# A change to a kernel

A Trainium2 kernel in raw Bass. Each change is traced through the code before it is run; then its result is given, and at the end why.

## The inputs

From the reference program:

~~~python
D_MODEL = 1024
BATCH = 1
SEQ = 256
DEPTH = 2
CHUNK = 64
Q_BLOCK = 128
EPS = 1e-6
ML_HEADS = 4
ML_HD = 256
ML_W = ML_HEADS * ML_HD
ML_CONV = 4
GLA_HEADS = 4
GLA_DK = 64
GLA_DV = 128
GLA_WK = GLA_HEADS * GLA_DK
GLA_W = GLA_HEADS * GLA_DV
GLA_RANK = 16
GLA_TAU = 16.0
DSA_HEADS = 4
DSA_HD = 128
DSA_W = DSA_HEADS * DSA_HD
IDX_HEADS = 8
IDX_DIM = 64
TOPK_MAX = 256
REL_BUCKETS = 32
REL_MAX_DIST = 128
D_MIX = ML_W + GLA_W + DSA_W
COLUMN_LAYOUT = (
    ('ml_q', ML_W), ('ml_k', ML_W), ('ml_v', ML_W), ('ml_o', ML_W), ('ml_z', ML_W),
    ('ml_i', ML_HEADS), ('ml_f', ML_HEADS),
    ('gla_q', GLA_WK), ('gla_k', GLA_WK), ('gla_v', GLA_W), ('gla_a', GLA_RANK), ('gla_r', GLA_W),
    ('dsa_q', DSA_W), ('dsa_k', DSA_W), ('dsa_v', DSA_W), ('dsa_z', DSA_W),
    ('idx_q', IDX_HEADS * IDX_DIM), ('idx_k', IDX_DIM), ('idx_w', IDX_HEADS),
)
N_IN = sum(width for _, width in COLUMN_LAYOUT)
DEPTH_2 = 1
D_FF = 2816
A_HEADS = 8
A_HEAD_DIM = 64
def setup_inputs(seed=0):
    out = dict(first_inputs(seed))
    for name, value in second_inputs(seed + 1).items():
        if name != "x":
            out[name + "_2"] = value
    return out
def setup_inputs(seed=0):
    import zlib
    import numpy as np
    out = dict(_drawn_inputs(seed))
    spreads = {}
    factors = {'ml_conv_b': 6.504,
     'ml_b_i': 64.0,
     'ml_norm_g': 4.247,
     'gla_b_a': 8.0,
     'gla_norm_g': 6.184,
     'dsa_q_g': 8.0,
     'dsa_k_g': 8.0,
     'rel_bias': 3.843,
     'ffn1_norm_2': 3.202,
     'mix_norm_2': 3.166,
     'gmlp_ln_g_2': 8.0,
     'gmlp_ln_b_2': 51.002,
     'gmlp_b_s_2': 4.285,
     'b_gate_2': 8.0,
     'ffn2_norm_2': 3.488}
    for name, (base, spread) in spreads.items():
        noise = np.random.default_rng([zlib.crc32(name.encode()), seed]).standard_normal(out[name].shape)
        drawn = base * np.exp(spread * noise) if base else spread * noise
        out[name] = jnp.asarray(drawn.astype(out[name].dtype))
    for name, factor in factors.items():
        out[name] = (out[name] * factor).astype(out[name].dtype)
    return out
~~~

## The kernel

This version passes the check below. Parts that the changes do not touch are left out, as marked.

~~~python
from contextlib import ExitStack
import numpy as np
import concourse.bass as bass
from concourse import mybir
F32 = mybir.dt.float32
F32R = mybir.dt.float32r
I32 = mybir.dt.int32
ALU = mybir.AluOpType
ACT = mybir.ActivationFunctionType
AX_X = mybir.AxisListType.X
P = 128
D = 1024
T = 256
KT = D // P
LAYERS = 2
EPS = 1e-6
RAW = 5
RING = 5
SLOT = 1024
R_IK, R_IQ, R_DQ, R_DK, R_GQ, R_GK, R_GV, R_DV = 1, 2, 6, 8, 10, 12, 14, 16
R_MQ, R_MV, R_DZ, R_GR, R_MO, R_MZ, R_END = 18, 34, 38, 42, 46, 54, 62
DQ_SLOT = 6
MQ_SLOT = 26
GATED = R_END - R_DZ
IN_SLOTS, OUT_SLOTS = 74, 16
EARLY, M_EARLY = 6, 8
# ... lines 27 to 29 left out
FFN_TILES = 2816 // P
FFN_SLOTS = 3 * FFN_TILES
MIX_IN_SLOTS, GATE_SLOTS, BRANCH_SLOTS, MIX_OUT_SLOTS = 20, 16, 8, 8
# ... lines 33 to 35 left out
MIX_OUT_AT = BRANCH_AT + BRANCH_SLOTS
FFN2_AT = MIX_OUT_AT + MIX_OUT_SLOTS
# ... lines 38 to 72 left out
C_ID, C_ONE, C_TRI = 0, P, 2 * P
# ... lines 74 to 78 left out
YS = 4
V_G, V_MG, V_GG, V_DQ, V_DK, V_GAINS = 0, 8, 16, 20, 21, 22
V_CW, V_CB, V_GB, V_BI, V_BF, V_WA = 22, 86, 102, 104, 105, 106
V_END = V_WA + 256
U_F1, U_MIX, U_F2, U_FIN, U_GAINS, U_B = 0, 8, 16, 24, 32, 32
U_END = U_B + 16
# ... lines 85 to 89 left out
N_UPDATES = 4
FINAL = LAYERS + 3
# ... lines 92 to 99 left out
def build(nc, d, out):
    ctx = ExitStack()
    with ctx:
# ... lines 103 to 107 left out
        ring = sb("ring", [P, RING, 2, SLOT], F32R)
# ... lines 109 to 112 left out
        gains2 = sb("gains2", [P, U_END])
# ... lines 114 to 117 left out
        ys = sb("ys", [P, YS, 2, T], F32R)
        var = sb("var", [P, 1024])
        rms = sb("rms", [P, 1024])
        iw = sb("iw", [P, 2, 8])
# ... lines 122 to 135 left out
        gs = sb("gs", [P, 3, 512])
# ... lines 137 to 146 left out
        wa = rden[:, :]
        tiny = sb("tiny", [P, 1])
        y = sb("y", [P, 16, T])
        xn = y[:, 0:8, :]
        rows = mq[:, 6, :]
        scaled = ex[:, 2:4, :]
        sqs = y[:, 8:16, :].rearrange("p a t -> p (a t)")
# ... lines 154 to 174 left out
        ps = [ctx.enter_context(nc.psum_tensor(f"ps{b}", [P, 512], F32)) for b in range(8)]
        var_ps, rms_ps = ps[7][:, 0:T], ps[7][:, T:2 * T]
# ... lines 177 to 183 left out
        bias_rows = nc.dram_tensor("bias_rows", [4, P, HOT], F32)
        ident = const[:, C_ID:C_ID + P]
        ones = const[:, C_ONE:C_ONE + P]
# ... lines 187 to 193 stand in the diff
        conv_out conv_e mqk_in ms mp mnum num_ev den den_sq hsq hssq hvar hrms
        sum_out x_new ffn_e ffn_h a_ps a_max a_e a_p a_T a_T_ev a_pv a_pv_ev
        at_done wT_in wT_cut ln_in ge_t ge_e ge_done ln_v ln_r vln sg sg_done mo_e merged stored""".split()
        S = {n: sem(n) for n in names}
# ... lines 198 to 200 left out
        def both(r):
            return r.rearrange("p (o t) -> p o t", o=1).broadcast_to((P, 2, T))
        block = ctx.enter_context(nc.Block())
        @block.sync
        def _(sp):
            def fetch(g, slot):
                p = g % LAYER_SLOTS
                if g < FFN1_AT and DQ_SLOT <= p < DQ_SLOT + 8:
                    first, q = slot - (p - DQ_SLOT) % 4, (p - DQ_SLOT) % 4
# ... lines 210 to 212 left out
                else:
                    sp.dma_start(raw[:, g % RAW, :], d["w"][slot]).then_inc(slot_in[g % RAW], 16)
            sp.dma_start(par[:, V_G:V_MG], d["par"][0][:, V_G:V_MG]).then_inc(S["g_in"], 16)
            fetch(0, 0)
            sp.dma_start(x[:, 4:KT, :], d["x"][:, 4:KT, :]).then_inc(x_in[1], 16)
            for g in range(1, RAW):
                fetch(g, g)
            sp.dma_start(const[:, C_LEV:], d["const"][:, C_LEV:]).then_inc(S["rest_in"], 16)
            sp.dma_start(par2[:], d["par2"]).then_inc(S["par2_in"], 16)
            def load_forget_weights(it):
                if it:
                    sp.wait_ge(S["gl_ps"], it)
                sp.dma_start(wa[64:80, :], d["par"][it][0:16, V_WA:V_END]).then_inc(S["wa_in"], 16)
            sp.wait_ge(S["pads"], 3)
# ... lines 227 to 235 left out
            def load_bias(it):
                sp.wait_ge(S["bias_out"], 16)
                sp.wait_ge(S["dvar"], it * 2 + 1)
                for u, (h0, nh, n, first) in enumerate(((0, 4, P, T - 1), (0, 2, T, P - 1), (2, 2, T, P - 1))):
                    src = bass.AP(bias_rows, h0 * P * HOT + first, [[HOT - 1, P], [P * HOT, nh], [1, n]])
                    sp.dma_start(biasm[:, u, :].rearrange("p (h n) -> p h n", h=nh), src)\
                        .then_inc(S["bias_in"], 16)
            for g in range(RAW, TOTAL_SLOTS):
                if g in (BIAS_AT, LAYER_SLOTS + BIAS_AT):
                    load_bias(g // LAYER_SLOTS)
                if g == LAYER_SLOTS:
# ... lines 247 to 259 stand in the diff
        def _(pool):
            step = Steps(pool, S["pool_steps"])
            def split(p, reg=0, per=0):
                g = p + RING
                if not on_vector(p):
                    pool.wait_ge(S["hi"], reg * per + (g + 1))
                    for a in range(0, SLOT, SLOT // 2):
                        part = slice(a, a + SLOT // 2)
                        last = pool.tensor_tensor(ring[:, g % RING, 1, part], raw[:, g % RAW, part],
                                                  ring[:, g % RING, 0, part].bitcast(F32), ALU.subtract)
# ... lines 270 to 275 left out
            pool.memset(wa[:], 0.0).then_inc(S["pads"], 1)
# ... lines 277 to 287 left out
            for it in range(LAYERS):
                def decay_mask(h):
                    pool.wait_ge(S["dec_e"], it * 4 + h + 1)
                    pool.tensor_tensor(dec[:, h, 0:P], dec[:, h, 0:P], tri, ALU.mult)
                    pool.tensor_tensor(dec[:, h, 2 * P:3 * P], dec[:, h, 2 * P:3 * P], tri,
                                       ALU.mult).then_inc(S["dec_m"], 1)
                def level_keys(lv):
# ... lines 295 to 298 left out
                    def first(ap):
# ... lines 300 to 317 left out
            def ffn(at):
                for p in range(at, at + FFN_SLOTS):
                    if p + RING < TOTAL_SLOTS:
                        split(p)
            ffn(FFN1_AT)
            pool.wait_ge(S["par2_in"], 16)
            wT = dec[:, :, :].rearrange("p a n -> p (a n)")[:, 0:1024].rearrange("p (g i) -> p g i", g=8)
            for p in range(MIX_AT, FFN2_AT):
                split(p)
                g = p - MIX_AT - 14
                if g == 0:
                    pool.wait_ge(S["wT_in"], 16)
# ... lines 330 to 338 stand in the diff
        def _(act):
            step = Steps(act, S["act_steps"])
            act.dma_start(x[:, 0:4, :], d["x"][:, 0:4, :]).then_inc(x_in[0], 16)
# ... lines 342 to 347 left out
            def inverse_root(n, v, r, ready, count, done):
                act.wait_ge(ready, count)
                step(act.activation(r, v, ACT.Ln))
                act.activation(r, r, ACT.Exp, scale=-0.5).then_inc(done, 1)
# ... lines 352 to 354 left out
            def split(p, reg=0, per=0):
                g = p + RING
                if p >= 0:
# ... lines 358 to 367 stand in the diff
                for k in ks:
                    if n is None:
                        act.wait_ge(x_in[k // 4], 16)
                    else:
                        act.wait_ge(S["x_new"], n * N_UPDATES + (k // 2 + 1))
                    act.activation(xs[:, k, 0, :], x[:, k, :], ACT.Identity, scale=g[:, col + k:col + k + 1])\
                        .then_inc(S["u_hi"], 1)
            def factor(n):
                inverse_root(n, var_ps, rms[:, 0:T], S["var0"], n + 1, S["rms0"])
            def norm(n, g, col, used):
                for k in range(KT):
                    act.wait_ge(S["x_f"], n * (KT // 2) + (k // 2 + 1))
                    if k < KT - 1:
                        act.wait_ge(S["xs_free"], n * (KT - 1) + (k + 1))
                    else:
                        act.wait_ge(S["slots_used"], used)
                    act.activation(xs[:, k, 0, :], xn_ps(k), ACT.Identity, scale=g[:, col + k:col + k + 1])\
                        .then_inc(S["x_hi"], 1)
# ... lines 386 to 395 left out
            for h in range(4):
                act.wait_ge(S["bias_ps"], h + 1)
                act.activation(relu4[:, h, :], ps[4 + h][:, 0:HOT], ACT.Copy, scale=-1.0).then_inc(S["bias_sb"], 1)
# ... lines 399 to 402 left out
            for it in range(LAYERS):
                act.wait_ge(S["par_in"], it * 16 + 16)
                def row_results():
                    act.wait_ge(S["early"], it * EARLY + 1)
# ... lines 407 to 412 left out
                def evacuate(r):
# ... lines 414 to 425 left out
                    elif r < R_MV:
# ... lines 427 to 429 left out
                        ins = act.activation(ca[:, m % 2, :], src[:, 0:T], ACT.Identity,
                                             scale=par[:, V_CW + 4 * m + 3:V_CW + 4 * m + 4],
# ... lines 432 to 437 left out
                    else:
                        m = r - R_DZ
                        if R_MO <= r < R_MZ:
                            dst = src[:, T:2 * T]
                        else:
                            dst = ex[:, m % 4, :]
                            if m >= 4:
                                act.wait_ge(S["gated"], it * GATED + m - 3)
                        ins = act.activation(dst, src[:, 0:T], ACT.Tanh, scale=0.5)
                    ins.then_inc(S["evac"], 1)
                def gate_softplus():
                    act.wait_ge(S["gatef"], it + 1)
                    step(act.activation(gate[0:4, G_E, :], gate[0:4, G_E, :], ACT.Exp, scale=-1.0))
                    act.activation(gate[0:4, G_E, :], gate[0:4, G_E, :], ACT.Ln, bias=1.0).then_inc(S["gateln"], 1)
# ... lines 452 to 454 left out
                        bank = ps[4 + 2 * (p % 2) + e]
                        act.activation(bank[:, 0:384], bank[:, 0:384], ACT.Relu).then_inc(S["idx_relu"], 1)
# ... lines 457 to 463 stand in the diff
                    act.wait_ge(S["gl_abs"], it + 1)
                    step(act.activation(gs[:, 1, :], gs[:, 1, :], ACT.Exp, scale=-1.0))
                    act.activation(gs[:, 1, :], gs[:, 1, :], ACT.Ln, bias=1.0).then_inc(S["gl_ln"], 1)
                def decay_top(h):
                    act.wait_ge(S["rows"], it * 4 + h + 1)
                    act.activation(emr[:, h, :], ps[6 + h % 2][:, T:2 * T], ACT.Exp, scale=-1.0).then_inc(S["emr_in"], 1)
                def decay(h):
                    act.wait_ge(S["dec_d"], it * 4 + h + 1)
                    act.activation(dec[:, h, :], dec[:, h, :], ACT.Exp, scale=-1.0).then_inc(S["dec_e"], 1)
                def level_exp(lv):
# ... lines 474 to 477 left out
                    dst = gs[:, 2, :].rearrange("p (m n) -> p m n", n=n)
# ... lines 479 to 482 left out
                def across():
                    act.wait_ge(S["lev_ps"], it * (LEVELS + 1) + LEVELS + 1)
                    for e in range(2):
                        act.activation(gax[:, e, :, :].rearrange("p a t -> p (a t)"), ps[6 + e][:, 0:T],
                                       ACT.Copy).then_inc(S["levx_ev"], 1)
                def dsa_square(w, tt):
                    if w:
                        act.wait_ge(S["evac"], it * R_END + R_DK + tt + 1)
# ... lines 491 to 498 left out
                def dsa_across(w, c):
                    act.wait_ge(S["tokT"], it * 4 + 2 * w + c + 1)
                    dst = dqk[:, 4 * w + 2 * c:4 * w + 2 * c + 2, :].rearrange("p a t -> p (a t)")
# ... lines 502 to 624 left out
            act.wait_ge(S["x_new"], (LAYERS + 1) * N_UPDATES)
# ... lines 626 to 628 left out
            def ffn(at, n, h_done, last):
                def gate_tanh(f):
                    act.wait_ge(S["ffn_t"], h_done + f + 1)
                    act.activation(ex[:, f % 2, :], ex[:, 2 + f % 2, :], ACT.Tanh, scale=0.5)\
                        .then_inc(S["ffn_e"], 1)
                def product_hi(f):
                    act.wait_ge(S["ffn_h"], h_done + f + 1)
                    act.activation(ys[:, f % YS, 0, :], ca[:, f % 2, :], ACT.Copy).then_inc(S["y_hi"], 1)
                def next_split(p):
                    if p + RING < TOTAL_SLOTS:
                        split(p)
                def tile(f):
                    p = at + 4 + 3 * (f - 2)
                    gate_tanh(f)
                    next_split(p)
                    product_hi(f)
                    next_split(p + 1)
                    if p + 2 < at + FFN_SLOTS - 2:
                        next_split(p + 2)
                log_and_exp()
                split(at)
                factor(n)
                act.preload_act_table(ACT.Tanh)
                split(at + 1)
                gate_tanh(0)
                gate_tanh(1)
                split(at + 2)
                product_hi(0)
                split(at + 3)
                product_hi(1)
                for f in range(2, FFN_TILES):
                    tile(f)
# ... lines 661 to 668 stand in the diff
            def m_evacuate(r):
                done = MIX_AT + (r + 1 if r < 8 else 12 if r < 10 else 16 if r < 12 else r + 5)
                act.wait_ge(S["slots_used"], done)
                src = ps[r % 4]
                if r < 10:
                    ins = act.activation(dv[:, r - 8, :], src[:, :], ACT.Copy)
                elif r < 12:
                    ins = act.activation(gv[:, r - 10, :], src[:, :], ACT.Copy)
                elif r < 16:
                    ins = act.activation(y[:, r - 12, :], src[:, 0:T], ACT.Copy)
                else:
                    c, dst = r - 16, mq if r < 24 else dqk
# ... lines 681 to 689 left out
            def turned(h):
# ... lines 691 to 693 left out
                act.activation(pml[:, h % 2, :], ps[7][:, 0:384], ACT.Copy).then_inc(S["a_T_ev"], 1)
# ... lines 695 to 698 left out
            def gelu_tanh(c):
                act.wait_ge(S["ge_t"], c + 1)
                act.activation(gs[:, c % 2, :], gs[:, c % 2, :], ACT.Tanh, scale=GELU_B).then_inc(S["ge_e"], 1)
            def branch_hi(k):
                if k < 4:
                    act.wait_ge(S["a_pv_ev"], k + 1)
                else:
                    act.wait_ge(S["sg_done"], k - 3)
                    act.wait_ge(S["xs_free"], (LAYERS + 1) * (KT - 1) + k - 3)
# ... lines 708 to 726 left out
            for r in range(M_EARLY):
                act.wait_ge(S["early"], LAYERS * EARLY + r + 1)
                act.sem_inc(S["evac"], 1)
# ... lines 730 to 738 left out
            def merged(n):
                act.wait_ge(S["merged"], n + 1)
                if n >= YS:
                    act.wait_ge(S["slots_used"], MIX_OUT_AT + n - YS + 1)
                act.activation(ys[:, n % YS, 0, :], mq[:, n, :], ACT.Copy).then_inc(S["y_hi"], 1)
# ... lines 744 to 746 left out
            for n in range(YS):
                merged(n)
            split(BRANCH_AT + KT - 1)
            for n in range(KT):
                if n < KT - 1:
                    split(MIX_OUT_AT + n)
                if n + YS < KT:
                    merged(n + YS)
            early(4, par2, U_F2)
            squares(4)
# ... lines 757 to 766 stand in the diff
            tt, ts, stt = dve.tensor_tensor, dve.tensor_scalar, dve.scalar_tensor_tensor
            def flat(ap):
                return ap.rearrange("p a t -> p (a t)")
            def refine(v, r):
                step(tt(v, v, r, ALU.mult))
                step(tt(v, v, r, ALU.mult))
                step(stt(r, v, -3.0, r, ALU.add, ALU.mult))
            def mean_square(dst, src, n, done):
                ts(dst, src, 1.0 / n, EPS, ALU.mult, ALU.add).then_inc(done, 1)
            def split(p, reg=0, per=0):
                g = p + RING
# ... lines 778 to 781 left out
            def early_lo(n, g, col, first=False, ks=range(KT)):
                for k in ks:
                    dve.wait_ge(S["u_hi"], n * KT + (k + 1))
                    if first and k % 2 == 0:
                        dve.wait_ge(x_in[k // 4], 16)
                        dve.sem_inc(S["x_new"], 1)
                    stt(xs[:, k, 1, :], x[:, k, :], g[:, col + k:col + k + 1], xs[:, k, 0, :].bitcast(F32),
                        ALU.mult, ALU.subtract).then_inc(S["u_lo"], 1)
            def add_squares(n):
                for b in range(1, 4):
                    dve.wait_ge(S["sq"], n * 4 + b + 1)
# ... lines 793 to 796 left out
                ins.then_inc(S["sq_sum"], 1)
            def factor(n, copy=False):
                dve.wait_ge(S["ssq"], n + 1)
                mean_square(var_ps, ps[4][:, 0:T], D, S["var0"])
                dve.wait_ge(S["rms0"], n + 1)
                v, r = var_ps, rms[:, 0:T]
                step(tt(v, v, r, ALU.mult))
                step(tt(v, v, r, ALU.mult))
                if copy:
                    stt(rms_ps, v, -3.0, r, ALU.add, ALU.mult)
                step(stt(r, v, -3.0, r, ALU.add, ALU.mult))
# ... lines 808 to 828 left out
            def update_x(n, slots, by):
                for b in range(4):
                    if b < 3:
                        dve.wait_ge(S["sum_out"], n * 3 + b + 1)
                    else:
                        dve.wait_ge(S["slots_used"], slots)
                    dst = flat(x[:, 2 * b:2 * b + 2, :])
                    ins = stt(dst, ps[4 + b][:, :], by, dst, ALU.mult, ALU.add)
                    ins.then_inc(S["x_new"], 1)
                dve.wait_ge(S["x_new"], n * N_UPDATES + 2 * N_UPDATES)
# ... lines 839 to 855 left out
            for it in range(LAYERS):
# ... lines 857 to 867 left out
                def gate_abs():
                    evacuated(0)
                    stt(gate[0:4, G_E, :], gate[0:4, G_F, :], -1.0, gate[0:4, G_F, :], ALU.mult, ALU.max).then_inc(S["gatef"], 1)
                def gate_scan():
                    dve.wait_ge(S["gateln"], it + 1)
                    step(stt(gate[0:4, G_LF, :], gate[0:4, G_F, :], 0.0, gate[0:4, G_E, :], ALU.min, ALU.subtract))
                    step(dve.tensor_tensor_scan(gate[0:4, G_CUM, :], gate[0:4, G_LF, :], gate[0:4, G_LF, :], 0.0,
                                                ALU.add, ALU.min))
                    tt(gate[0:4, G_A, :], gate[0:4, G_I, :], gate[0:4, G_CUM, :], ALU.subtract).then_inc(S["arow"], 1)
                    dve.wait_ge(S["arow"], it * 3 + 1)
                    dve.tensor_tensor_scan(gate[0:4, G_M, :], gate[0:4, G_A, :], gate[0:4, G_A, :], 0.0,
                                           ALU.max, ALU.max).then_inc(S["arow"], 1)
                    dve.wait_ge(S["arow"], it * 3 + 2)
                    tt(gate[0:4, G_FM, :], gate[0:4, G_CUM, :], gate[0:4, G_M, :], ALU.add).then_inc(S["arow"], 1)
                def gate_columns():
                    dve.wait_ge(S["gateT"], it + 1)
                    dve.tensor_copy(aT[:, :, :], ps[4][:, 384:392].rearrange("p (t h) -> p t h", t=2))\
                        .then_inc(S["gateT_ev"], 1)
# ... lines 886 to 892 stand in the diff
                    for e in range(2):
                        h = 2 * p + e
                        dve.wait_ge(S["idx_relu"], it * 8 + h + 1)
                        for k, (a, b) in enumerate(((0, P), (P, 3 * P))):
                            src, w = ps[4 + 2 * (p % 2) + e][:, a:b], iw[:, k, h:h + 1]
                            if h == 0:
                                ins = ts(score[:, a:b], src, w, None, ALU.mult)
                            else:
                                ins = stt(score[:, a:b], src, w, score[:, a:b], ALU.mult, ALU.add)
# ... lines 902 to 906 left out
                def forget_abs():
                    dve.wait_ge(S["gl_x"], it + 1)
                    stt(gs[:, 1, :], gs[:, 0, :], -1.0, gs[:, 0, :], ALU.mult, ALU.max).then_inc(S["gl_abs"], 1)
# ... lines 910 to 928 left out
                def decay(h):
                    dve.wait_ge(S["emr_in"], it * 4 + h + 1)
# ... lines 931 to 950 left out
                def level_distance(lv):
# ... lines 952 to 956 left out
                    here = cum_ps.rearrange("p c (m n) -> p c m n", n=n)
# ... lines 958 to 968 left out
                def level_take(lv):
# ... lines 970 to 975 left out
                    for e in range(2):
                        src = ps[6 + e][:, :].rearrange("p (a m n) -> p a m n", a=4, n=n)[:, :, :, half:]
                        dst = gat4[:, e, :, :].rearrange("p a (m n) -> p a m n", n=n)[:, :, :, half:]
# ... lines 979 to 1023 left out
                def convolve(m):
                    evacuated(R_MQ + m)
                    w = par[:, V_CW + 4 * m:V_CW + 4 * m + 4]
                    dst = ca[:, m % 2, :]
# ... lines 1028 to 1040 left out
                def conv_silu(m):
                    dve.wait_ge(S["conv_e"], it * 16 + m + 1)
                    dst = mq[:, m, :] if m < 8 else mk[:, m - 8, :]
# ... lines 1044 to 1148 left out
            def ffn(at, n, h_done, y_done, last):
# ... lines 1150 to 1153 left out
                def up(f, slot):
                    dve.wait_ge(S["slots_used"], slot + 1)
                    stt(ca[:, f % 2, :], ps[2 * (f % 2) + 1][:, 0:T], -0.5, rms[:, 0:T], ALU.mult, ALU.mult)\
                        .then_inc(S["ffn_u"], 1)
                def up_gate(f):
                    dve.wait_ge(S["ffn_u"], h_done + f + 1)
                    step(tt(ca[:, f % 2, :], ca[:, f % 2, :], ex[:, 2 + f % 2, :], ALU.mult))
                def product(f):
                    dve.wait_ge(S["ffn_e"], h_done + f + 1)
# ... lines 1163 to 1190 left out
                product(1)
                product_lo(1)
                split(at + 2)
# ... lines 1194 to 1201 stand in the diff
                        split(p)
            ffn(FFN1_AT, 2, 0, LAYERS * OUT_SLOTS, False)
            def softmax(h):
                dve.wait_ge(S["a_ps"], h + 1)
                L = lg[:, h % 2, 0:384]
                step(stt(L, ps[4 + h % 2][:, 0:384], -1.0, const[:, C_CAUS:C_CAUS + 384], ALU.mult, ALU.subtract))
# ... lines 1208 to 1217 left out
            def gelu_in(c):
                dve.wait_ge(S["evac"], LAYERS * R_END + (12 if c < 2 else 16))
# ... lines 1220 to 1251 left out
            def spatial(pr):
# ... lines 1253 to 1255 left out
                dst = ps[4 + pr][:, T:2 * T]
# ... lines 1257 to 1293 left out
            dve.wait_ge(S["evac"], LAYERS * R_END + 32)
            y_done = LAYERS * OUT_SLOTS + FFN_TILES
            def merge(n):
# ... lines 1297 to 1300 left out
                tt(mq[:, n, :], a, dqk[:, n, :], ALU.add).then_inc(S["merged"], 1)
            for n in range(KT):
                if n == KT - 1:
                    for i in range(YS):
                        split_y(mq[:, i, :], i % YS, y_done + i + 1)
                split(BRANCH_AT + n)
                merge(n)
            for n in range(KT):
                if n < KT - 1:
                    split(MIX_OUT_AT + n)
                if n + YS < KT:
                    split_y(mq[:, n + YS, :], n % YS, y_done + n + YS + 1)
            update_x(3, FFN2_AT, 0.5)
            early_lo(4, par2, U_F2)
# ... lines 1315 to 1326 stand in the diff
            def sum_squares(n):
                if n == 0:
                    pe.wait_ge(S["bias_sb"], 1)
                    pe.wait_ge(S["const_in"], 16)
                pe.wait_ge(S["sq_sum"], n + 1)
                for c in range(2):
                    last = mm(ps[4][:, 0:T], ones, sqs[:, c * T:(c + 1) * T], start=(c == 0), stop=(c == 1))
                last.then_inc(S["ssq"], 1)
            PARTS = ((0, 0), (0, 1), (1, 0))
            def tile_product(bank, half, slot, rhs, ks=range(KT), at=0, ready=None, freed=False, first=True, final=True):
# ... lines 1337 to 1339 left out
                for i, (k, wp, xp) in enumerate(order):
# ... lines 1341 to 1345 left out
                    if freed and (wp, xp) == PARTS[-1] and k < KT - 1:
                        last.then_inc(S["xs_free"], 1)
                return last
            def around_squares(bank, slot, n):
                tile_product(bank, 0, slot, xs_part, range(KT // 2), final=False)
                sum_squares(n)
                tile_product(bank, 0, slot, xs_part, range(KT // 2, KT), first=False).then_inc(S["slots_used"], 1)
# ... lines 1353 to 1369 left out
            def first_two(a, b, rhs, ready):
                def part(bank, slot, k, wp, xp, start=False, stop=False):
                    return mm(ps[bank][:, 0:T], ring[:, slot % RING, wp, k * P:(k + 1) * P], rhs(k, xp),
                              start=start, stop=stop)
# ... lines 1374 to 1397 left out
            def sum_slot(slot, at, first, last_one):
                for n in range(KT):
                    for j, (wp, xp) in enumerate(PARTS):
                        ins = mm(ps[4 + n // 2][:, n % 2 * T:(n % 2 + 1) * T],
                                 ring[:, slot % RING, wp, n * P:(n + 1) * P], ys[:, at, xp, :],
                                 start=(first and n % 2 == 0 and j == 0), stop=(last_one and j == 2),
                                 skip_group_check=True)
                    if last_one and n % 2 and n < KT - 1:
                        ins.then_inc(S["sum_out"], 1)
                ins.then_inc(S["slots_used"], 1)
            def early_ready(n):
                def ready(k, part):
                    if part == 0:
                        pe.wait_ge(S["u_hi"], n * KT + (k + 1))
                    else:
                        pe.wait_ge(S["u_lo"], n * KT + (k + 1))
                return ready
            def norm_ready(n):
                def ready(k, part):
                    if part == 0:
                        pe.wait_ge(S["x_hi"], n * KT + (k + 1))
                    else:
                        pe.wait_ge(S["x_lo"], n * KT + (k + 1))
# ... lines 1421 to 1434 left out
            for it in range(LAYERS):
# ... lines 1436 to 1439 left out
                def bank_free(r):
# ... lines 1441 to 1444 left out
                    elif r - 4 >= EARLY:
                        evacuated(r - 4)
                    elif r >= 4:
                        pe.wait_ge(S["early"], it * EARLY + r - 4 + 1)
# ... lines 1449 to 1456 stand in the diff
                    pe.wait_ge(S["arow"], it * 3 + 1)
                    pe.wait_ge(S["idx_used"], it * 4 + 1)
                    for tt in range(2):
                        last = mm(ps[4][:, 384 + 4 * tt:388 + 4 * tt], gate[0:4, G_A, tt * P:(tt + 1) * P],
                                  ident[0:4, 0:4], start=True, stop=True)
                    last.then_inc(S["gateT"], 1)
                def spread_rows(h):
                    if h == 0:
                        pe.wait_ge(S["gateT_ev"], it + 1)
# ... lines 1466 to 1468 left out
                    elif h > 1:
                        pe.wait_ge(S["emr_in"], it * 4 + h - 1)
                        pe.wait_ge(S["dec_d"], it * 4 + h - 1)
                    mm(ps[6 + h % 2][:, :], pick[:, h, :], rows_r, start=True, stop=True).then_inc(S["rows"], 1)
# ... lines 1473 to 1480 stand in the diff
                    else:
                        pe.wait_ge(S["idx_used"], it * 4 + p - 1)
                    two = ps[4 + 2 * (p % 2)], ps[5 + 2 * (p % 2)]
                    halves = [slice(64 * e, 64 * e + 64) for e in range(2)]
                    for e, rows in enumerate(halves):
                        mm(two[e][:, 0:P], iq[rows, p, 0:P], ik[rows, 0:P], start=True, stop=True)
                    for e, rows in enumerate(halves):
                        mm(two[e][:, P:3 * P], iq[rows, p, P:T], ik[rows, :],
# ... lines 1489 to 1496 stand in the diff
                        pe.wait_ge(S["k_scaled"], it + 1)
                    else:
# ... lines 1499 to 1509 left out
                def level(lv):
# ... lines 1511 to 1514 left out
                    else:
                        evacuated(R_GK + 1)
                        pe.wait_ge(S["gl_x"], it + 1)
                        pe.wait_ge(S["dec_d"], it * 4 + 4)
                        pe.wait_ge(S["emr_in"], it * 4 + 4)
                    for tt in range(2) if lv < LEVELS else (0,):
                        for pr in range(2):
# ... lines 1522 to 1527 left out
                            for e in range(2):
                                rows = slice(64 * e, 64 * e + 64)
# ... lines 1530 to 1550 left out
                def dsa_logits(u):
# ... lines 1552 to 1557 left out
                    heads, n, ts = (range(4), P, slice(0, P)) if u == 0 else \
# ... lines 1559 to 1614 left out
                def ml_squares(g):
# ... lines 1616 to 1618 left out
                    sq = mq[:, 4 * g:4 * g + 4, :].rearrange("p (h c) t -> p h c t", h=2)
# ... lines 1620 to 1637 left out
                for p in range(IN_SLOTS):
                    done = results_at(p)
                    if p in VALUE_SLOTS:
                        r, q = VALUE_SLOTS[p]
# ... lines 1642 to 1647 stand in the diff
                            pe.wait_ge(S["x_lo"], it * KT + 2 * q + 2)
                        value_slot((r % 4, (r + 1) % 4), p, q, r < R_GQ)
                    else:
# ... lines 1651 to 1654 left out
                        elif r > 1:
# ... lines 1656 to 1659 left out
                            tile_product(r % 4, 0, p, xs_part, freed=(r == EARLY - 1)).then_inc(S["slots_used"], 1)
# ... lines 1661 to 1672 left out
                for i in range(OUT_SLOTS):
                    arrived(IN_SLOTS + i)
                    pe.wait_ge(S["y_lo"], it * OUT_SLOTS + (i + 1))
# ... lines 1676 to 1682 stand in the diff
                here(at + 2)
                around_squares(2, at + 2, n)
                here(at + 3)
                tile_product(3, 0, at + 3, xs_part).then_inc(S["slots_used"], 1)
                for f in range(2, FFN_TILES):
                    slot = at + 4 + 3 * (f - 2)
                    if f == 2:
                        pe.wait_ge(S["ffn_t"], h_done + 1)
                    else:
                        pe.wait_ge(S["y_lo"], y_done + f - 1)
                    here(slot)
                    tile_product(2 * (f % 2), 0, slot, xs_part).then_inc(S["slots_used"], 1)
                    here(slot + 1)
                    if f == 2:
                        pe.wait_ge(S["ffn_u"], h_done + 1)
                    tile_product(2 * (f % 2) + 1, 0, slot + 1, xs_part).then_inc(S["slots_used"], 1)
# ... lines 1699 to 1705 stand in the diff
                    pe.wait_ge(S["y_lo"], y_done + f + 1)
                    sum_slot(slot, f % YS, False, f == FFN_TILES - 1)
            ffn(FFN1_AT, 2, 0, LAYERS * OUT_SLOTS)
            def m_evac(r):
                pe.wait_ge(S["evac"], LAYERS * R_END + r + 1)
            def scores2(h):
                rows = slice(64 * (h % 2), 64 * (h % 2) + 64)
# ... lines 1713 to 1765 left out
            for p in range(MIX_IN_SLOTS + GATE_SLOTS):
                slot = MIX_AT + p
                if 8 <= p < 16:
# ... lines 1769 to 1773 left out
                    if r == M_EARLY:
                        pe.wait_ge(S["x_hi"], LAYERS * KT + 2 * q + 2)
                        pe.wait_ge(S["x_lo"], LAYERS * KT + 2 * q + 2)
# ... lines 1777 to 1793 left out
            for n in range(KT):
# ... lines 1795 to 1800 left out
                for g in range(2):
                    last = tile_product(n % 4, g, slot, lambda k, part: branch(4 * g + k, part), range(4), at=4 * g,
                                        ready=(lambda k, part: pe.wait_ge(
                                            S["b_lo" if part else "b_hi"], 4 * g + k + 1)) if n == 0 else None)
                    if n == KT - 1 and g == 0:
                        last.then_inc(S["at_done"], 1)
                last.then_inc(S["slots_used"], 1)
            for k in range(KT):
# ... lines 1809 to 1821 stand in the diff
    large = exact + (np.log(np.maximum(n, 1).astype(np.float32) / np.float32(exact))
                     / np.float32(np.log(128 / exact)) * np.float32(half - exact)).astype(np.int32)
    return np.where(rel > 0, half, 0) + np.where(n < exact, n, np.minimum(large, half - 1))
# ... lines 1825 to 1848 left out
def layer_weights(w, wo):
# ... lines 1850 to 1852 left out
    c, at = {}, 0
# ... lines 1854 to 1856 left out
    rows = np.zeros((D, P), np.float32)
# ... lines 1858 to 1868 left out
def kernel(**a):
# ... lines 1870 to 1880 left out
    both = in_tiles(np.concatenate([a["w_branch_attn_2"][0], a["w_branch_gmlp_2"][0]], 0))
# ... lines 1882 to 1916 left out
~~~

## The check

Each version is built for the chip and then run in the instruction-level simulator with its race detector on. The run must end, and the outputs must be finite and agree with the reference within bounds. A version can fail by a data race, a semaphore race, a deadlock, NaN or inf, wrong values, a read of memory that it has not written, or a refusal by the build. The simulator fills memory that was never written with NaN and refuses most reads of bytes that still belong to an earlier tile.

## Change 1, to the kernel above

~~~diff
--- before.py
+++ after.py
@@ -187,7 +187,7 @@
         tri = const[:, C_TRI:C_TRI + P]
         names = """g_in const_in par_in par2_in rb_in bias_ps bias_sb bias_out bias_in pads hi y_hi y_lo x_f x_hi b_hi b_lo rest_in tap
         dve_steps act_steps pool_steps slots_used evac gated
-        sq ssq var0 rms0 u_hi u_lo early xs_free sq_sum rms_last last_f x_g ffn_t ffn_u x_lo gatef gateln arow gateT gateT_ev iwT iwT_ev rows dec_d dec_e dec_m emr_in
+        sq ssq var0 rms0 end_out end_x end_sq end_fold end_var end_rms end_r end_ps end_xg end_sb u_hi u_lo early xs_free sq_sum last_f ffn_t ffn_u x_lo gatef gateln arow gateT gateT_ev iwT iwT_ev rows dec_d dec_e dec_m emr_in
         gl_ps gl_x gl_abs gl_ln gl_cum lev_d lev_e lev_q lev_k lev_ps lev_ev levx_ev
         gout gout_ev gsq gssq gvar grms idx_ps idx_relu idx_used pen
         dsq dvar drms k_scaled q_fac tokT dqk_in rows_hi rows_lo bias_r pick_in wa_in dl_ps dl dl_max dl_e dl_p dT dT_ev dpv dpv_ev
@@ -247,13 +247,11 @@
                     load_forget_weights(1)
                 sp.wait_ge(lo[g % RAW], g // RAW)
                 fetch(g, stored_at(g))
-            for k in range(0, KT, 2):
-                if k < KT - 2:
+            for k in (0, 2, 6, 4):
+                if k == 6:
+                    sp.wait_ge(S["last_f"], 1)
+                else:
                     sp.wait_ge(S["x_f"], FINAL_AT + k // 2 + 1)
-                    if k == KT - 4:
-                        sp.wait_ge(S["last_f"], 1)
-                else:
-                    sp.wait_ge(S["last_f"], 2)
                 sp.dma_start(out[:, k:k + 2, :], xn[:, k:k + 2, :]).then_inc(S["stored"], 16)
             sp.wait_ge(S["stored"], 16 * (KT // 2))
         @block.gpsimd
@@ -330,9 +328,8 @@
                 if 0 <= g < 8:
                     pool.tensor_tensor(wT[:, g, :], wT[:, g, :], tri, ALU.mult).then_inc(S["wT_cut"], 1)
             ffn(FFN2_AT)
-            pool.wait_ge(S["x_g"], 3)
-            pool.wait_ge(S["rms_last"], 1)
-            pool.tensor_tensor(xn[:, KT - 3, :], xn[:, KT - 3, :], rms[:, 0:T], ALU.mult).then_inc(S["last_f"], 1)
+            pool.wait_ge(S["end_xg"], 8)
+            pool.wait_ge(S["end_sb"], 1)
             pool.tensor_tensor(xn[:, KT - 2:KT, :], xn[:, KT - 2:KT, :], both(rms[:, 0:T]), ALU.mult)\
                 .then_inc(S["last_f"], 1)
         @block.scalar
@@ -358,10 +355,10 @@
                     act.wait_ge(S["slots_used"], reg * per + (p + 1))
                 act.wait_ge(slot_in[g % RAW], reg * (16 * per // RAW) + 16 * (g // RAW + 1))
                 act.activation(ring[:, g % RING, 0, :], raw[:, g % RAW, :], ACT.Copy).then_inc(S["hi"], 1)
-            def squares(n, last=False):
+            def squares(n):
                 for b in range(4):
                     act.wait_ge(S["x_new"], n * N_UPDATES + (b + 1))
-                    act.activation(ps[3][:, :] if b == 0 and not last else sqs[:, b * 512:(b + 1) * 512],
+                    act.activation(ps[3][:, :] if b == 0 else sqs[:, b * 512:(b + 1) * 512],
                                    x[:, 2 * b:2 * b + 2, :].rearrange("p a t -> p (a t)"), ACT.Square)\
                         .then_inc(S["sq"], 1)
             def early(n, g, col, ks=range(KT)):
@@ -457,7 +454,7 @@
                 def forget_gate():
                     act.wait_ge(S["gl_ps"], it + 1)
                     for c in range(2):
-                        ins = act.activation(gs[:, 0, c * T:(c + 1) * T], ps[5][:, c * T:(c + 1) * T],
+                        ins = act.activation(gs[:, 0, c * T:(c + 1) * T], ps[1][:, c * T:(c + 1) * T],
                                              ACT.Identity, bias=par[:, V_GB + c:V_GB + c + 1])
                     ins.then_inc(S["gl_x"], 1)
                 def forget_softplus():
@@ -661,8 +658,7 @@
                 if not last:
                     act.wait_ge(S["par2_in"], 16)
                     early(n + 1, par2, U_MIX)
-                squares(n + 1, last)
-                if not last:
+                    squares(n + 1)
                     for p in range(at + FFN_SLOTS - 2, at + FFN_SLOTS):
                         split(p)
             ffn(FFN1_AT, 2, 0, False)
@@ -757,10 +753,29 @@
             split(FFN2_AT - 1)
             ffn(FFN2_AT, 4, FFN_TILES, True)
             log_and_exp()
-            for k in range(KT - 3, KT):
+            def end_square(a, b):
+                act.wait_ge(S["end_x"], a // 2 + 1 if b - a == 2 else a - 2)
+                act.activation(sqs[:, a * T:b * T], x[:, a:b, :].rearrange("p a t -> p (a t)"), ACT.Square)\
+                    .then_inc(S["end_sq"], 1)
+            def end_gain(k):
                 act.activation(xn[:, k, :], x[:, k, :], ACT.Identity, scale=gains2[:, U_FIN + k:U_FIN + k + 1])\
-                    .then_inc(S["x_g"], 1)
-            factor(FINAL)
+                    .then_inc(S["end_xg"], 1)
+            end_square(0, 2)
+            end_square(2, 4)
+            for k in range(3):
+                end_gain(k)
+            end_square(4, 6)
+            end_square(6, 7)
+            end_square(7, 8)
+            for k in range(3, 5):
+                end_gain(k)
+            act.wait_ge(S["end_var"], 1)
+            step(act.activation(rms[:, 512:514], var[:, 0:2], ACT.Ln))
+            act.activation(rms[:, 512:514], rms[:, 512:514], ACT.Exp, scale=-0.5).then_inc(S["end_rms"], 1)
+            for k in range(5, 8):
+                end_gain(k)
+            act.wait_ge(S["end_ps"], 1)
+            act.activation(rms[:, 0:T], ps[5][:, 0:T], ACT.Copy).then_inc(S["end_sb"], 1)
         @block.vector
         def _(dve):
             step = Steps(dve, S["dve_steps"])
@@ -886,7 +901,7 @@
                     dve.wait_ge(S["gateT_ev"], it + 1)
                 def index_columns():
                     dve.wait_ge(S["iwT"], it + 1)
-                    ts(iw[:, :, :], ps[4][:, 0:16].rearrange("p (t h) -> p t h", t=2), 8.0 ** -0.5, None,
+                    ts(iw[:, :, :], ps[0][:, 0:16].rearrange("p (t h) -> p t h", t=2), 8.0 ** -0.5, None,
                        ALU.mult).then_inc(S["iwT_ev"], 1)
                     dve.wait_ge(S["iwT_ev"], it + 1)
                 def index_sum(p):
@@ -1194,8 +1209,8 @@
                 split(at + 3)
                 for f in range(2, FFN_TILES):
                     tile(f)
-                update_x(n, at + FFN_SLOTS, 0.25)
                 if not last:
+                    update_x(n, at + FFN_SLOTS, 0.25)
                     early_lo(n + 1, par2, U_MIX)
                     add_squares(n + 1)
                     for p in range(at + FFN_SLOTS - 2, at + FFN_SLOTS):
@@ -1315,12 +1330,34 @@
             add_squares(4)
             split(FFN2_AT - 1)
             ffn(FFN2_AT, 4, FFN_TILES, y_done + KT, True)
-            factor(FINAL, True)
-            dve.sem_inc(S["rms_last"], 1)
-            for k in range(KT - 3):
-                ins = stt(xn[:, k, :], x[:, k, :], gains2[:, U_FIN + k:U_FIN + k + 1], rms_ps, ALU.mult, ALU.mult)
-                if k % 2 or k == KT - 4:
-                    ins.then_inc(S["x_f"], 1)
+            def end_update(a, b):
+                dve.wait_ge(S["end_out"], a // 2 + 1 if b - a == 2 else a - 2)
+                dst = flat(x[:, a:b, :])
+                stt(dst, ps[4 + a // 2][:, a % 2 * T:a % 2 * T + (b - a) * T], 0.25, dst, ALU.mult, ALU.add)\
+                    .then_inc(S["end_x"], 1)
+            def end_fold(a, b, n, squares_done):
+                dve.wait_ge(S["end_sq"], squares_done)
+                return tt(sqs[:, a * T:(a + n) * T], sqs[:, a * T:(a + n) * T], sqs[:, b * T:(b + n) * T], ALU.add)
+            end_update(0, 2)
+            end_update(2, 4)
+            end_fold(0, 2, 2, 2).then_inc(S["end_fold"], 1)
+            end_update(4, 6)
+            dve.wait_ge(S["end_fold"], 1)
+            end_fold(0, 1, 1, 2).then_inc(S["end_fold"], 1)
+            end_update(6, 7)
+            end_fold(4, 5, 1, 3).then_inc(S["end_fold"], 1)
+            end_update(7, 8)
+            dve.wait_ge(S["ssq"], FINAL + 1)
+            mean_square(var[:, 0:2], ps[4][:, 0:2], D, S["end_var"])
+            dve.wait_ge(S["end_rms"], 1)
+            v, r = var[:, 0:2], rms[:, 512:514]
+            step(tt(v, v, r, ALU.mult))
+            step(tt(v, v, r, ALU.mult))
+            stt(r, v, -3.0, r, ALU.add, ALU.mult).then_inc(S["end_r"], 1)
+            dve.wait_ge(S["end_ps"], 1)
+            for k in range(0, KT - 2, 2):
+                dve.wait_ge(S["end_xg"], k + 2)
+                tt(xn[:, k:k + 2, :], xn[:, k:k + 2, :], both(ps[5][:, 0:T]), ALU.mult).then_inc(S["x_f"], 1)
         @block.tensor
         def _(pe):
             mm = pe.matmul
@@ -1449,8 +1486,9 @@
                 def index_columns():
                     evacuated(0)
                     pe.wait_ge(S["rest_in"], 16)
+                    pe.wait_ge(S["early"], it * EARLY + 5)
                     for tt in range(2):
-                        last = mm(ps[4][:, 8 * tt:8 * tt + 8], rows[:, tt * P:(tt + 1) * P], ident[:, 96:104],
+                        last = mm(ps[0][:, 8 * tt:8 * tt + 8], rows[:, tt * P:(tt + 1) * P], ident[:, 96:104],
                                   start=True, stop=True)
                     last.then_inc(S["iwT"], 1)
                 def gate_columns():
@@ -1473,8 +1511,8 @@
                 def index_logits(p):
                     evacuated(R_IQ + 3)
                     if p == 0:
-                        pe.wait_ge(S["iwT_ev"], it + 1)
-                        pe.wait_ge(S["gl_x"], it + 1)
+                        pe.wait_ge(S["x_hi"], it * KT + 4)
+                        pe.wait_ge(S["x_lo"], it * KT + 4)
                     elif p == 1:
                         pe.wait_ge(S["x_hi"], (it + 1) * KT)
                         pe.wait_ge(S["x_lo"], (it + 1) * KT)
@@ -1489,8 +1527,9 @@
                            start=True, stop=True).then_inc(S["idx_ps"], 1)
                 def forget_gate():
                     pe.wait_ge(S["wa_in"], 16 * it + 16)
+                    pe.wait_ge(S["early"], it * EARLY + 6)
                     for c in range(2):
-                        last = mm(ps[5][:, c * T:(c + 1) * T], wa[:, c * P:(c + 1) * P], rows, start=True, stop=True)
+                        last = mm(ps[1][:, c * T:(c + 1) * T], wa[:, c * P:(c + 1) * P], rows, start=True, stop=True)
                     last.then_inc(S["gl_ps"], 1)
                 def dsa_across(w, c):
                     if w:
@@ -1642,6 +1681,9 @@
                         if q == 0:
                             bank_free(r)
                             bank_free(r + 1)
+                        if q == 0 and r == R_DK:
+                            pe.wait_ge(S["iwT_ev"], it + 1)
+                            pe.wait_ge(S["gl_x"], it + 1)
                         arrived(p)
                         if r == EARLY:
                             pe.wait_ge(S["x_hi"], it * KT + 2 * q + 2)
@@ -1676,7 +1718,30 @@
                     sum_slot(IN_SLOTS + i, i % YS, i == 0, i == OUT_SLOTS - 1)
             def here(n):
                 pe.wait_ge(lo[n % RAW], n // RAW + 1)
-            def ffn(at, n, h_done, y_done):
+            def end_sums(slot, y_done):
+                first = FFN_TILES - 3
+                def part(n, tiles):
+                    for i in tiles:
+                        for j, (wp, xp) in enumerate(PARTS):
+                            ins = mm(ps[4 + n // 2][:, n % 2 * T:(n % 2 + 1) * T],
+                                     ring[:, (slot + i) % RING, wp, n * P:(n + 1) * P], ys[:, (first + i) % YS, xp, :],
+                                     start=False, stop=(i == 2 and j == 2), skip_group_check=True)
+                    return ins
+                here(slot + 1)
+                pe.wait_ge(S["y_lo"], y_done + first + 2)
+                for n in range(4):
+                    part(n, (0, 1))
+                here(slot + 2)
+                pe.wait_ge(S["y_lo"], y_done + first + 3)
+                for n in range(4):
+                    ins = part(n, (2,))
+                    if n % 2:
+                        ins.then_inc(S["end_out"], 1)
+                part(4, (0, 1, 2))
+                part(5, (0, 1, 2)).then_inc(S["end_out"], 1)
+                part(6, (0, 1, 2)).then_inc(S["end_out"], 1)
+                part(7, (0, 1, 2)).then_inc(S["end_out"], 1)
+            def ffn(at, n, h_done, y_done, last=False):
                 here(at)
                 here(at + 1)
                 first_two((0, at), (1, at + 1), xs_part, early_ready(n))
@@ -1699,7 +1764,11 @@
                     here(slot + 2)
                     if f == 2:
                         pe.wait_ge(S["y_lo"], y_done + 1)
-                    sum_slot(slot + 2, (f - 2) % YS, f == 2, False)
+                    if not last or f < FFN_TILES - 1:
+                        sum_slot(slot + 2, (f - 2) % YS, f == 2, False)
+                if last:
+                    end_sums(at + FFN_SLOTS - 3, y_done)
+                    return
                 for f in range(FFN_TILES - 2, FFN_TILES):
                     slot = at + FFN_SLOTS - FFN_TILES + f
                     here(slot)
@@ -1809,13 +1878,24 @@
                 here(MIX_OUT_AT + k)
                 pe.wait_ge(S["y_lo"], LAYERS * OUT_SLOTS + FFN_TILES + k + 1)
                 sum_slot(MIX_OUT_AT + k, k % YS, k == 0, k == KT - 1)
-            ffn(FFN2_AT, 4, FFN_TILES, LAYERS * OUT_SLOTS + FFN_TILES + KT)
-            for b in range(N_UPDATES):
-                pe.wait_ge(S["sq"], FINAL * N_UPDATES + b + 1)
-                for a in range(2):
-                    last = mm(ps[4][:, 0:T], ones, sqs[:, (2 * b + a) * T:(2 * b + a + 1) * T],
-                              start=(b == 0 and a == 0), stop=(b == N_UPDATES - 1 and a == 1))
-            last.then_inc(S["ssq"], 1)
+            ffn(FFN2_AT, 4, FFN_TILES, LAYERS * OUT_SLOTS + FFN_TILES + KT, True)
+            def end_squares(k, first=False, final=False):
+                for c in range(2):
+                    last = mm(ps[4][:, c:c + 1], sqs[:, k * T + c * P:k * T + (c + 1) * P], ones[:, 0:1],
+                              start=(first and c == 0), stop=(final and c == 1), skip_group_check=True)
+                return last
+            pe.wait_ge(S["end_fold"], 3)
+            end_squares(0, first=True)
+            end_squares(4)
+            pe.wait_ge(S["end_sq"], 4)
+            end_squares(6)
+            pe.wait_ge(S["end_sq"], 5)
+            end_squares(7, final=True).then_inc(S["ssq"], 1)
+            pe.wait_ge(S["end_r"], 1)
+            for c in range(2):
+                last = mm(ps[5][:, c * P:(c + 1) * P], rms[:, 512 + c:513 + c].broadcast_to((P, P)), ident,
+                          start=True, stop=True)
+            last.then_inc(S["end_ps"], 1)
 def bucket(rel):
     half, exact = 16, 8
     n = np.abs(rel)
~~~

### Trace

1. The diff, hunk by hunk.
 - Names: drops `rms_last` and `x_g`, adds ten `end_*` semaphores.
 - SP: stores `xn` pairs in the order 0, 2, 6, 4, on `x_f` and `last_f`.
 - Pool: one final multiply on `xn[6:8]`, waiting for `end_xg` and `end_sb`.
 - ACT `squares`: loses `last`. `forget_gate` reads `ps[1]` in place of `ps[5]`. The last ffn skips `squares`. A new tail has `end_square`, `end_gain`, a root on two columns, and a copy of `ps[5]` to `rms`.
 - DVE: `index_columns` reads `ps[0]`. The last `update_x` is replaced by `end_update`, folds, refinement and three multiplies.
 - PE: index columns go to `ps[0]` and the forget gate to `ps[1]`. Logits 0 get new waits, and slot `R_DK` waits for `iwT_ev` and `gl_x`. `end_sums`, `end_squares` and a row spread into `ps[5]` are added.

2. Stores. Do the counts still match? DVE increments `x_f` for k = 0, 2, 4, three times. SP waits for `FINAL_AT` + 1, + 2, and + 3 at k = 4. `last_f` is incremented once, by Pool, and k = 6 waits for 1. Four stores give 64 on `stored`, which equals `16 * (KT // 2)`. Closed.

3. Index columns in `ps[0]`. The earlier tenant is r = 4, whose drain is `early` number 5; for `ps[1]` it is r = 5, number 6. The new waits are exactly those. The next tenant is r = 8 = `R_DK`, on banks 0 and 1, and PE waits there for `iwT_ev` and `gl_x`. Logits 0 write `ps[4]` and `ps[5]`, so they must follow the readers of normalised tiles 0 to 3; `x_hi` and `x_lo` at `it * KT + 4` match that if the tiles lie two to a bank. The call sites and `xn_ps` are left out, so the queue order is not settled here; nothing printed contradicts it.

4. `end_sums` slots. With f = 21 the loop has `slot` = at + 61, and its third slot is at + 63, product tile 19. The call passes at + 66 - 3 = at + 63 and `first` = 19. The loop runs `here(slot + 2)` before skipping the sum. Tile 19 is covered by `y_lo` at `y_done + f - 1` = + 20, tile 20 by + 21, tile 21 by + 22. The `ys` indices are 3, 0, 1. `start=False` continues the group opened at f = 2. The three final slots no longer increment `slots_used`; the waiting `update_x` is gone too, and the last split under `p + RING < TOTAL_SLOTS` needs only an earlier slot. No hang.

5. `end_out` values: n = 1 gives 1, n = 3 gives 2, part 5 gives 3, part 6 gives 4, part 7 gives 5. DVE waits are 1, 2, 3 for the pairs, then a - 2 = 4 for (6, 7) and 5 for (7, 8). `end_x` runs 1 to 5, and ACT waits for the same numbers. Values agree.

6. Banks of those reads. Tiles 0 and 1 are in `ps[4]`; PE increments after both. Tiles 2 and 3 are in `ps[5]`, tiles 4 and 5 in `ps[6]`, again after both. Is bank 7 treated the same way? `part(6, (0, 1, 2)).then_inc(S["end_out"], 1)` releases DVE, which reads `ps[7][:, 0:256]`. The next PE line is `part(7, (0, 1, 2))`, nine matmuls writing `ps[7][:, 256:512]`, with no wait in front of it. Columns differ, the 2 KiB bank and all four quadrants are the same. The Trainium skill's PSUM page states that a TensorE write and a VectorE access in one bank and quadrant at once collide, disjoint columns included. The replaced `update_x` released bank 7 only by the final `slots_used`. Nothing orders the read against part 7.

7. Can timing separate them? After `end_out` = 3, DVE has one 512-column update and one 256-column fold, while PE has the nine matmuls of part 6. DVE is then at or near its wait for 4, and part 7 starts immediately after part 6. An overlap is expected rather than rare.

8. Squares. Fold 1 adds tiles 2, 3 onto 0, 1; fold 2 adds 1 onto 0 behind `end_fold` 1; fold 3 adds 5 onto 4 with `end_sq` 3. PE waits for `end_fold` 3, then `end_sq` 4 and 5, and sums tiles 0, 4, 6, 7. All eight are counted once. In `ps[4]` the first matmul clears the bank bits; column 1 then finds a clear bit and overwrites. The later ones accumulate. The bank's DVE read of x tiles precedes `end_fold`. `ssq` reaches 6 = `FINAL + 1`.

9. Root and spread. ACT writes `rms[:, 512:514]` and DVE refines it to (v r r - 3) r, the same factor as the old `factor`. PE multiplies a broadcast column by `ident`: out[m, n] = rms[n, 512 + c], the wanted row on every partition. The stationary operand lies in SBUF with step 0 in the free dimension; the Trainium skill does not say that this is refused. `end_r` orders it. Old readers of `rms[:, 0:T]` in ffn finish before the ACT copy, through `ffn_u`, PE and the tail. Values are finite and right.

10. After `end_ps`, ACT copies from `ps[5]` while DVE multiplies from `ps[5]`. `end_xg` 2 has long passed, so these two reads overlap too. The PSUM page counts reads against reads as collisions. This is a second unguarded bank, though milder if a checker tests only writes.

11. `xn` is tiles 0 to 7 of `y` and `sqs` is tiles 8 to 15, so the gains do not touch the squares. Pool waits for all eight gains and for `end_sb`. Closed.

12. Weighing. Arithmetic, slot indices and counts hold. The fault met first is bank 7: the DVE read of tile 6 beside PE's write of tile 7, then the two readers of `ps[5]`. The forecast is a PSUM bank conflict; the doubt is whether the detector applies the rule per bank or only to overlapping bytes.

Verdict before the run: it fails with a data race (chance of passing: 44 in 100).

### Result

The version failed with a data race.

~~~text
PsumBankConflict: PSUM bank conflict (core 0): DVE READ(ps7) and the earlier PE WRITE(ps7) both use PSUM bank 7, partitions 0-31, and nothing orders them: the earlier instruction is PE instruction #8554 and engine DVE is only synchronized with PE instructions through #8545.
Prior Instruction I-16443 :  PE Matmult out=[dt.float32@ps7_set+256:[[512, 128], [1, 256]]] in=[dt.float32r@ys_set+512:[[2048, 128], [1, 256]], dt.float32r@ring_set+8064:[[10240, 128], [1, 128]]] start_tensor_calc=False stop_tensor_calc=True tile_size=(128, 128) tile_position=(0, 0)  update:S[end_out]++1
Current Instruction I-6865 : DVE TensorScalarPtr wait:S[end_out]>=4 out=[dt.float32@x_set+1536:[[2048, 128], [1, 256]]] in=[dt.float32@ps7_set:[[512, 128], [1, 256]], 0.25, dt.float32@x_set+1536:[[2048, 128], [1, 256]]] op0=AluOpType.mult reverse0=False op1=AluOpType.add reverse1=False apply_transpose=False is_tensor_scalar_addr=False is_scalar_tensor_tensor=True is_tensor_tensor_scan=False negate_second_output=False  update:S[end_x]++1
~~~

## Trying a fix

Step 6 found it: PE #8554, writing `ps7_set+256` for tile 7, is unordered with DVE I-6865, reading `ps7_set` after `end_out` 4. Bank 7 needs one release after `part(7, ...)`. Step 10's slip in `ps[5]` needs DVE to wait for ACT's `end_sb`.

~~~diff
--- before.py
+++ after.py
@@ -1332,5 +1332,5 @@
             ffn(FFN2_AT, 4, FFN_TILES, y_done + KT, True)
             def end_update(a, b):
-                dve.wait_ge(S["end_out"], a // 2 + 1 if b - a == 2 else a - 2)
+                dve.wait_ge(S["end_out"], a // 2 + 1)
                 dst = flat(x[:, a:b, :])
                 stt(dst, ps[4 + a // 2][:, a % 2 * T:a % 2 * T + (b - a) * T], 0.25, dst, ALU.mult, ALU.add)\
@@ -1355,5 +1355,5 @@
             step(tt(v, v, r, ALU.mult))
             stt(r, v, -3.0, r, ALU.add, ALU.mult).then_inc(S["end_r"], 1)
-            dve.wait_ge(S["end_ps"], 1)
+            dve.wait_ge(S["end_sb"], 1)
             for k in range(0, KT - 2, 2):
                 dve.wait_ge(S["end_xg"], k + 2)
@@ -1740,5 +1740,5 @@
                 part(4, (0, 1, 2))
                 part(5, (0, 1, 2)).then_inc(S["end_out"], 1)
-                part(6, (0, 1, 2)).then_inc(S["end_out"], 1)
+                part(6, (0, 1, 2))
                 part(7, (0, 1, 2)).then_inc(S["end_out"], 1)
             def ffn(at, n, h_done, y_done, last=False):
~~~

`end_out` now ends at 4, after `part(7, ...)`. `a // 2 + 1` gives 1, 2, 3, 4, 4, so both reads of bank 7 follow its last write. `end_x` still runs to 5. ACT's copy needs only `end_ps`, so the DVE wait for `end_sb` makes no cycle and separates the two `ps[5]` readers. The remaining doubt is a second fault in the spread, the one-column sums or left-out lines, which the stop may have hidden. Chance of passing: 86 in 100.

The patched version passed the check.

The run confirms that the patched version passes; it was not run on a chip. The patch cures the bank 7 fault. It gives up the overlap of tile 6's update with `part(7, ...)`, and that of ACT's copy with DVE's `ps[5]` multiplies. No run shows that the check needs the `end_sb` hunk. A second spread into `ps[6]`, free by then, for one of the two readers would be another way to mend `ps[5]`.

## Why change 1 failed

The Trainium skill's PSUM page decides the case: PSUM is guarded by bank and quadrant, not by address. Before the change, `update_x` read bank 7 only after the final `slots_used`.

On a chip, harm comes where the accesses overlap in time: the page reports `PSUM_COLLISION` and wrong data for the reader, disjoint columns included.

The trace in hindsight. Step 6 decided it, and that step holds. Step 7's expected overlap was not timed. The result settles step 12's doubt: the checker applies the rule per bank, to disjoint columns too.

Step 10's pair, ACT and DVE both reading `ps[5]` after `end_ps`, was not reached, since the run stopped earlier. The patched version orders the two reads, so no run shows whether the checker would refuse them. The PSUM page counts two such reads as a collision.

Step 3 rested partly on left-out call sites and `xn_ps`, and step 9 left the step-0 stationary operand open. The patched version keeps both the moved banks and that operand, and passes.

To carry over. When a change splits the drain of a PSUM bank into halves, check that every later matmul into the same bank and quadrant, whatever its columns, is ordered against the first half's reader: either the reader's release comes after it, or it waits for the reader. Also check whether two engines now read one bank and quadrant after the same signal with nothing ordering the two reads.
